# A change to a kernel

A Trainium2 kernel in Tile for eight cores. Each change is traced through the code before it is run; then its result is given, and at the end why.

## The inputs

From the reference program:

~~~python
D_MODEL = 1024
BATCH = 1
SEQ = 512
DEPTH = 2
N_HEADS_A = 8
D_COMP_A = 32
D_V_A = 2 * D_COMP_A
WIDTH_A = N_HEADS_A * D_V_A
ROPE_DIMS = D_COMP_A // 4
ROPE_THETA = 500000.0
Q_BLOCK = 128
WIDTH_B = 512
CONV_WIDTH = 31
N_GROUPS_C = 4
GROUP_C = 128
WIDTH_C = N_GROUPS_C * GROUP_C
N_BRANCH = 3
IN_WIDTH = 3 * WIDTH_A + 2 * WIDTH_B + WIDTH_C
D_FF = -(-8 * D_MODEL // (3 * 256)) * 256
EPS = 1e-6
kernel_name = 'hybrid_diffattn_conformer_fnet_gated'
_drawn_inputs = setup_float32
def setup_float32(seed: int = 0) -> dict:
    key = jax.random.key(0)
    ks = jax.random.split(key, 24)
    f32 = jnp.float32
    L, D = DEPTH, D_MODEL
    def nrm(k, shape, scale):
        return jax.random.normal(k, shape, f32) * scale
    return {
        'x': nrm(ks[0], (BATCH, SEQ, D), 1.0),
        'norm1_g': 1.0 + nrm(ks[1], (L, D), 0.02),
        'w_in': nrm(ks[2], (L, D, IN_WIDTH), D ** -0.5),
        'qnorm_g': 1.0 + nrm(ks[3], (L, D_COMP_A), 0.02),
        'knorm_g': 1.0 + nrm(ks[4], (L, D_COMP_A), 0.02),
        'lambda_q1': nrm(ks[5], (L, D_COMP_A), 0.1),
        'lambda_k1': nrm(ks[6], (L, D_COMP_A), 0.1),
        'lambda_q2': nrm(ks[7], (L, D_COMP_A), 0.1),
        'lambda_k2': nrm(ks[8], (L, D_COMP_A), 0.1),
        'subln_g': 1.0 + nrm(ks[9], (L, D_V_A), 0.02),
        'w_proj_a': nrm(ks[10], (L, WIDTH_A, D), WIDTH_A ** -0.5),
        'conv_w': nrm(ks[11], (L, CONV_WIDTH, WIDTH_B), CONV_WIDTH ** -0.5),
        'conv_b': nrm(ks[12], (L, WIDTH_B), 0.02),
        'conv_ln_g': 1.0 + nrm(ks[13], (L, WIDTH_B), 0.02),
        'conv_ln_b': nrm(ks[14], (L, WIDTH_B), 0.02),
        'w_proj_b': nrm(ks[15], (L, WIDTH_B, D), WIDTH_B ** -0.5),
        'w_proj_c': nrm(ks[16], (L, WIDTH_C, D), WIDTH_C ** -0.5),
        'w_gate': nrm(ks[17], (L, D, N_BRANCH * D), D ** -0.5),
        'b_gate': nrm(ks[18], (L, N_BRANCH * D), 0.02),
        'w_out': nrm(ks[19], (L, D, D), D ** -0.5),
        'norm2_g': 1.0 + nrm(ks[20], (L, D), 0.02),
        'w_ffn_in': nrm(ks[21], (L, D, 2 * D_FF), D ** -0.5),
        'w_ffn_out': nrm(ks[22], (L, D_FF, D), D_FF ** -0.5),
    }
def setup_float32(seed=0):
    import zlib
    import numpy as np
    out = dict(_drawn_inputs(seed))
    spreads = {}
    factors = {'qnorm_g': 4.694,
     'knorm_g': 6.361,
     'lambda_k2': 3.086,
     'subln_g': 4.676,
     'conv_b': 3.154,
     'conv_ln_g': 5.307,
     'conv_ln_b': 5.81,
     'b_gate': 8.0,
     'norm2_g': 3.223}
    for name, (base, spread) in spreads.items():
        noise = np.random.default_rng([zlib.crc32(name.encode()), seed]).standard_normal(out[name].shape)
        drawn = base * np.exp(spread * noise) if base else spread * noise
        out[name] = __import__('jax').numpy.asarray(drawn.astype(out[name].dtype))
    for name, factor in factors.items():
        out[name] = (out[name] * factor).astype(out[name].dtype)
    return out
def setup_inputs():
    return {k: jnp.asarray(v).astype(jnp.bfloat16) for k, v in setup_float32(0).items()}
~~~

## The kernel

This version passes the check below. Parts that the changes do not touch are left out, as marked.

~~~python
import math
import numpy as np
import ml_dtypes
import concourse.bass as bass
from concourse import mybir
AF = mybir.ActivationFunctionType
ALU = mybir.AluOpType
AX = mybir.AxisListType
BF = mybir.dt.bfloat16
F32 = mybir.dt.float32
I32 = mybir.dt.int32
EPS = 1e-6
# ... lines 13 to 15 left out
T = S // NC_
# ... lines 17 to 43 left out
def kernel(tc, ins, outs):
# ... lines 45 to 52 left out
    V, A, PE, GP = nc.vector, nc.scalar, nc.tensor, nc.gpsimd
    with tc.sbuf_pool(name="w", bufs=1) as wp, tc.sbuf_pool(name="wk", bufs=2) as wk, tc.sbuf_pool(name="w1", bufs=1) as w1, \
# ... lines 55 to 75 left out
        with tc.collective(replica_groups=G8, shared_outs=[t[:] for t in {id(t): t for t in rb.values()}.values()], sems=NSEM) as cc:
# ... lines 77 to 94 left out
            def load_win(l):
                w = W[l]["win"] = wp.tile([128, 8, 448], BF, name=f"win{l}", tag="win")
                wv = ins["w_in"][l].rearrange("(k p) f -> p k f", p=128)
                for i in range(5):
                    ld(out=w[:, :, 64 * i:64 * i + 64], in_=wv[:, :, bass.ds(pid * 64 + 512 * i, 64)])
                    if i == 1 and l == 0:
                        ld(out=xts[1][:], in_=xv[:, NB:2 * NB, :])
                        ld(out=cwt[:], in_=ins["conv_w"].rearrange("l t c -> (l t) c")[:, own64])
                        ld(out=rowq[:, 0:64], in_=ins["qnorm_g"].rearrange("l e -> (l e)").unsqueeze(0))
                        ld(out=rowq[:, 64:128], in_=ins["knorm_g"].rearrange("l e -> (l e)").unsqueeze(0))
# ... lines 105 to 160 left out
            ld(out=row[:, 0:128], in_=ins["subln_g"].rearrange("l e -> (l e)").unsqueeze(0))
            for i, n in enumerate(["lambda_q1", "lambda_k1", "lambda_q2", "lambda_k2"]):
                ld(out=row[:, 128 + 64 * i:192 + 64 * i], in_=ins[n].rearrange("l e -> (l e)").unsqueeze(0))
# ... lines 164 to 174 left out
            def run(g, n=10 ** 6):
                for _ in range(n):
                    if next(g, None) is None:
                        break
            def later(n, g):
                for _ in range(n):
                    yield 1
                yield from g
            def steps(g, n):
                for _ in range(n):
                    if next(g, None) is None:
                        return
                    yield 1
# ... lines 188 to 190 left out
            def par(*gens):
                gens = list(gens)
                while gens:
                    gens = [g for g in gens if next(g, None) is not None]
# ... lines 195 to 212 left out
            def spread(ps, h, b, P):
                for i in range(2):
                    PE.matmul(ps, h[:, i, b:b + 1].to_broadcast([128, P]), ident, start=(i == 0), stop=(i == 1))
            def bcast(h, n, dst):
                ps = sm_t([128, n * 128])
                for b in range(n):
                    spread(ps[:, b * 128:(b + 1) * 128], h, b, 128)
                A.activation(dst, ps[:], AF.Copy)
            warm = wk.tile([128, 1], F32, name="warm")
            V.memset(warm[:], 0.0)
            A.activation(warm[:], warm[:], AF.Exp)
            wz = wp.tile([128, 512], BF, name="wz")
            V.memset(wz[:], 0.0)
            def busy(ps, n):
                N = ps.shape[-1]
                for _ in range(n):
                    PE.matmul(ps, wz[:, 0:128], wz[:, 0:N], start=True, stop=True)
            psd = mm_t([128, 512])
            busy(psd[:], 8)
            psg = sm_t([128, 8], BF)
            PE.transpose(psg[:], smg[:], ident[0:8, 0:8])
            g1 = wp.tile([128, 8], F32, name="g1")
            V.tensor_copy(g1[:], psg[:])
            vxp = wp.tile([128, 4], F32, name="vxp")
            vx = wp.tile([128, 4], F32, name="vx0")
            rs0 = wp.tile([128, 4], F32, name="rs0")
            rbc0 = wp.tile([128, 512], F32, name="rbc0")
            wq_hi = w1.tile([128, 8, 128], BF, name="wq_hi")
            wq_lo = w1.tile([128, 8, 128], BF, name="wq_lo")
            w0 = W[0]["win"]
            def x_in(c):
                for h in range(2):
                    ps = at_t([128, 4, T], BF)
                    for k in range(4):
                        for b in range(NB):
                            PE.transpose(ps[:, k, b * 128:(b + 1) * 128], xts[c][:, b, (4 * h + k) * 128:(4 * h + k + 1) * 128], ident)
                    V.tensor_copy(rb["x3", c][:, 4 * h:4 * h + 4, :], ps[:])
            def x_g(c, ks):
                for k in ks:
                    if c or k > 5:
                        GP.tensor_scalar(rb["x2", 0, c][:, k, :], rb["x3", c][:, k, :], g1[:, k:k + 1], None, op0=ALU.mult)
                    else:
                        A.activation(rb["x2", 0, c][:, k, :], rb["x3", c][:, k, :], AF.Copy, scale=g1[:, k:k + 1])
            def x_stat(c, bs=range(NB)):
                for b in bs:
                    junk = wk.tile([128, 1024], BF, name="junk", tag="l1")
                    A.activation(junk[:], xts[c][:, b, :], AF.Square, accum_out=vxp[:, c * NB + b:c * NB + b + 1])
            def x_vx(c):
                V.tensor_scalar(vx[:, c * NB:(c + 1) * NB], vxp[:, c * NB:(c + 1) * NB], 1.0 / 1024, EPS, op0=ALU.mult, op1=ALU.add)
            def w_hilo(k):
                A.activation(wq_hi[:, k, :], w0[:, k, 0:128], AF.Copy, scale=g1[:, k:k + 1])
                if k in (3, 6):
                    wg_ = wk.tile([128, 128], F32, name="wg_")
                    GP.tensor_scalar(wg_[:], w0[:, k, 0:128], g1[:, k:k + 1], None, op0=ALU.mult)
                    GP.tensor_tensor(wq_lo[:, k, :], wg_[:], wq_hi[:, k, :], op=ALU.subtract)
                    return
                V.scalar_tensor_tensor(wq_lo[:, k, :], w0[:, k, 0:128], g1[:, k:k + 1], wq_hi[:, k, :], op0=ALU.mult, op1=ALU.subtract)
            gqk = wp.tile([128, 2, 4, 32], F32, name="gqk")
            def gqk_in():
# ... lines 272 to 279 stand in the diff
            sgt = wp.tile([128, 2, 64], F32, name="sgt")
            dgw = []
            def small_params():
                psm = sm_t([128, 32], BF)
                PE.transpose(psm[:], sm[:], ident[0:32, 0:32])
                V.tensor_copy(smT[:], psm[:])
                V.tensor_scalar(smh[:], psm[:], 0.5, None, op0=ALU.mult)
                V.tensor_copy(smT[0:64, 17:23], smT[64:128, 17:23])
                V.tensor_copy(smh[0:64, 17:23], smh[64:128, 17:23])
            taps = wp.tile([128, 2, 16], BF, name="taps")
            GP.memset(taps[64:128, :, 15:16], 0.0)
            def tap_params():
                pt = sm_t([128, 2, 31])
                for h in range(2):
                    PE.matmul(pt[64 * h:64 * h + 64].rearrange("p l t -> p (l t)"), cwt[:], ident[0:62, 0:62], start=True, stop=True)
                V.tensor_scalar(taps[0:64], pt[0:64, :, 0:31:2], 0.5, None, op0=ALU.mult)
                V.tensor_scalar(taps[64:128, :, 0:15], pt[64:128, :, 1:31:2], 0.5, None, op0=ALU.mult)
            def tap_diag(l):
                d = wp.tile([128, 16, 64], BF, name=f"dgw{l}")
                GP.tensor_tensor(d[:], eye2.unsqueeze(1).to_broadcast([128, 16, 64]),
                                 taps[:, l, :].unsqueeze(2).to_broadcast([128, 16, 64]), op=ALU.mult)
                dgw.append(d)
            def lam_params():
                prow = mm_t([128, 384])
                PE.matmul(prow[:], ones[0:1, :], row[:], start=True, stop=True)
                rowb = wk.tile([128, 384], F32, name="rowb", tag="l1")
                A.activation(rowb[:], prow[:], AF.Copy)
                yield 1
                lamp = wk.tile([128, 2, 64], F32, name="lamp")
                rl = rowb[:, 128:384].rearrange("p (i t e) -> p i t e", i=2, t=2)
                V.tensor_tensor(lamp[:], rl[:, :, 0], rl[:, :, 1], op=ALU.mult)
                lams = wk.tile([128, 4], F32, name="lams")
                V.tensor_reduce(lams[:], lamp[:].rearrange("p i (l e) -> p (i l) e", l=2), axis=AX.X, op=ALU.add)
                yield 1
                lame = wk.tile([128, 4], F32, name="lame")
                A.activation(lame[:], lams[:], AF.Exp)
                V.tensor_tensor(nlam[:], lame[:, 2:4], lame[:, 0:2], op=ALU.subtract)
                for l in range(2):
                    li = 0.8 - 0.6 * math.exp(-0.3 * l)
                    V.tensor_scalar(nlam[:, l:l + 1], nlam[:, l:l + 1], -li, None, op0=ALU.add)
                    V.tensor_scalar(sgt[:, l, :], rowb[:, 64 * l:64 * l + 64], 1.0 - li, None, op0=ALU.mult)
            xo = [wk.tile([128, T], F32, name=f"xo0_{c}", tag=f"xr{c}") for c in range(NC_)]
            def x_own():
# ... lines 323 to 325 left out
                for c in range(NC_):
                    A.activation(xo[c][:], ps[:, c * T:(c + 1) * T], AF.Copy)
# ... lines 328 to 331 left out
            rbc = [rbc0[:, c * T:(c + 1) * T] for c in range(NC_)]
# ... lines 333 to 345 left out
            def qk_sq(P1):
                sq = wk.tile([128, NB, 128], F32, name="qk_sq")
                A.activation(sq[:], P1[:], AF.Square)
                return sq
            def qk_chain(l, c, P1, sq, qk3):
# ... lines 351 to 355 left out
                def rope():
                    V.tensor_tensor(ra[:], t1[:, :, :, 0:8], cw[:, :, 0].unsqueeze(2).to_broadcast([128, NB, 4, 8]), op=ALU.mult)
                    yield 1
                    V.tensor_tensor(rb_[:], t1[:, :, :, 0:8], cw[:, :, 1].unsqueeze(2).to_broadcast([128, NB, 4, 8]), op=ALU.mult)
# ... lines 360 to 364 left out
                V.tensor_tensor(t1[:], P1[:].rearrange("p b (g e) -> p b g e", g=4),
                                gqk[:, l].unsqueeze(1).to_broadcast([128, NB, 4, 32]), op=ALU.mult)
# ... lines 367 to 374 left out
                V.scalar_tensor_tensor(ms[:], vxc[c].unsqueeze(2).to_broadcast([128, NB, 4]), EPS, ms[:], op0=ALU.mult, op1=ALU.add)
# ... lines 376 to 382 left out
                V.tensor_tensor(qf[:], t1[:].rearrange("p b g e -> p (b g) e"), rq[:].unsqueeze(2).to_broadcast([128, NB * 4, 32]), op=ALU.mult)
                yield 1
                qfv = qf[:].rearrange("p (b g) e -> p b g e", g=4)
                A.activation(qk3[:, :, :, 0:32], qfv, AF.Copy)
                A.activation(qk3[:, :, 0:2, 64:96], qfv[:, :, 0:2], AF.Copy)
                A.activation(qk3[:, :, 2:4, 32:64], qfv[:, :, 2:4], AF.Copy)
# ... lines 389 to 394 left out
            def tk(c, qk3):
                for t_, dstT in ((1, kT), (0, qT)):
                    pk = at_t([128, 2, T], BF)
                    for j in range(2):
                        for b in range(NB):
                            PE.transpose(pk[0:96, j, b * 128:(b + 1) * 128], qk3[:, b, 2 * t_ + j, :], ident)
                    if t_:
                        V.tensor_copy(dstT[0:96, :, c * T:(c + 1) * T], pk[0:96])
                    else:
                        A.activation(dstT[0:96, :, c * T:(c + 1) * T], pk[0:96], AF.Copy)
            def v_in(l, c):
                w, X = W[l], xin[c]
                Pv = mm_t([128, NB, 64])
                for b in range(NB):
                    for k in range(8):
                        PE.matmul(Pv[:, b, :], X[:, k, b * 128:(b + 1) * 128], w["win"][:, k, 128:192], start=(k == 0), stop=(k == 7))
                return Pv
            def v_post(c, Pv):
                V.tensor_tensor(vt[:, c * NB:(c + 1) * NB, 0:64], Pv[:], rsc[c].unsqueeze(2).to_broadcast([128, NB, 64]), op=ALU.mult)
            def glu_pe(l, c):
                w, X = W[l], xin[c]
                P3 = mm_t([128, T])
                for k in range(8):
                    PE.matmul(P3[:], w["win"][:, k, 192:320], X[:, k, :], start=(k == 0), stop=(k == 7))
                return P3
            def glu_a(c, P3):
                sg = wk.tile([128, T], F32, name="glu_s")
                V.tensor_tensor(sg[:], P3[:], rbc[c], op=ALU.mult)
                th = wk.tile([64, T], F32, name="glu_t")
                A.activation(th[:], sg[64:128, :], AF.Tanh, scale=0.5)
                return sg, th
            def glu_b(c, sg, th):
                V.scalar_tensor_tensor(gpad[0:64, 15 + c * T:15 + (c + 1) * T], th[:], 1.0, sg[0:64, :], op0=ALU.add, op1=ALU.mult)
                A.activation(gpad[64:128, 14 + c * T:14 + (c + 1) * T], gpad[0:64, 15 + c * T:15 + (c + 1) * T], AF.Copy)
            def four_in(l, c):
                four_act(c, four_pe(l, c))
            def four_pe(l, c, P2=None, bs=range(NB)):
                w, X = W[l], xin[c]
                P2 = P2 or mm_t([128, NB, 128])
                for b in bs:
                    for k in range(8):
                        PE.matmul(P2[:, b, :], X[:, k, b * 128:(b + 1) * 128], w["win"][:, k, 320:448], start=(k == 0), stop=(k == 7))
                return P2
            def four_act(c, P2):
                rs, b0 = rsc[c], c * NB
                for b in range(NB):
# ... lines 441 to 447 stand in the diff
                    yield 1
                cv = w1.tile([128, T], F32, name="cv")
                cvb = w1.tile([128, T], BF, name="cvb")
                cq = w1.tile([128, T], BF, name="cq")
                cbias = smT[:, 17 + l:18 + l]
                A.activation(cvb[:], P4[:], AF.Identity, bias=cbias)
                A.activation(cq[:], P4[:], AF.Square, bias=cbias)
                A.activation(cv[:], P4[:], AF.Identity, bias=cbias)
                cvs.append((cv, cvb, cq))
            def conv_stat(l, cvb, cq):
                pst = sm_t([128, NB, 2, 2])
                for b in range(NB):
                    f = slice(b * 128, b * 128 + 128)
                    PE.matmul(pst[:, b, 0, :], cvb[:, f], hsel, start=True, stop=True)
                    PE.matmul(pst[:, b, 1, :], cq[:, f], hsel, start=True, stop=True)
                cst = wk.tile([128, 8], F32, name="cst")
                li_ = V.tensor_copy(cst[:].rearrange("p (c b t) -> p c b t", c=2, b=NB), pst[:].rearrange("p b t c -> p c b t"))
                xchg(rb["cs", l][:], cst[:], repeat="R p f -> S p R f")
                held[:] = [li_]
                load_wfi(l)
                load_wfo(l)
            def fourier(l):
                P5 = mm_t([128, 512])
                for b in range(4):
                    PE.matmul(P5[:], ft[:, b, :], tab[:, b, :], start=(b == 0), stop=(b == 3))
                yield 1
                fab = w1.tile([128, 512], BF, name="fab")
                A.activation(fab[:], P5[:], AF.Copy)
                yield 1
                P6 = mm_t([128, 256])
                PE.matmul(P6[:], CcT, fab[:, 0:256], start=True, stop=False)
                PE.matmul(P6[:], nScT, fab[:, 256:512], start=False, stop=True)
                frp = wk.tile([128, 256], BF, name="frp")
                A.activation(frp[:], P6[:], AF.Copy)
                xchg(rb["fr", l][:], frp[:], repeat="R p f -> S p R f")
            def ln_chain(l):
                red = wk.tile([128, 8], F32, name="ln_red")
                V.tensor_reduce(red[:], rb["cs", l][:].rearrange("p r f -> p f r"), axis=AX.X, op=ALU.add)
                yield 1
                V.tensor_scalar(red[:], red[:], 1.0 / 512, None, op0=ALU.mult)
                yield 1
                rv = red[:].rearrange("p (b t) -> p b t", t=2)
                lv = wk.tile([128, 4], F32, name="ln_v")
                lrm = wk.tile([128, 8], F32, name="ln_m")
                V.tensor_tensor(lv[:], rv[:, :, 0], rv[:, :, 0], op=ALU.mult)
                yield 1
                V.tensor_tensor(lv[:], rv[:, :, 1], lv[:], op=ALU.subtract)
                yield 1
                V.tensor_scalar(lv[:], lv[:], 0.0, EPS, op0=ALU.max, op1=ALU.add)
                yield 1
                yield from rsqrt(lv[:], lrm[:, 0:4], 4)
                V.tensor_tensor(lrm[:, 4:8], rv[:, :, 0], lrm[:, 0:4], op=ALU.mult)
                yield 1
                yield from hilo(lnh, lrm[:], 8, 1.0)
            def ln_apply(l, cv):
                ps = sm_t([128, 2, T])
                for i in range(2):
                    for b in range(4):
                        spread(ps[64 * (b // 2):64 * (b // 2) + 64, i, (b % 2) * 128:(b % 2) * 128 + 128], lnh, 4 * i + b, 64)
                yn = w1.tile([128, T], F32, name="yn")
                V.tensor_tensor(yn[:], cv[:], ps[:, 0, :], op=ALU.mult)
                yield 1
                V.tensor_tensor(yn[:], yn[:], ps[:, 1, :], op=ALU.subtract)
                yield 1
                V.tensor_scalar(yn[:], yn[:], smh[:, 19 + l:20 + l], smh[:, 21 + l:22 + l], op0=ALU.mult, op1=ALU.add)
                yt = w1.tile([128, T], F32, name="yt")
                A.activation(yt[:], yn[:], AF.Tanh)
                yield 1
                for c in range(NC_):
                    p = slice(64 * c, 64 * c + 64)
                    V.scalar_tensor_tensor(pay_ab[c][64:128, :], yt[p, :], 1.0, yn[p, :], op0=ALU.add, op1=ALU.mult)
                    yield 1
            def attn_s(c, b, mx, pool):
                for j in range(2):
                    pS = pool([128, 512])
                    PE.matmul(pS[:], qT[0:96, j, (c * NB + b) * 128:(c * NB + b + 1) * 128], kT[0:96, j, :], start=True, stop=True)
                    V.tensor_reduce(mx[:, j, b:b + 1], pS[:], axis=AX.X, op=ALU.max)
                    yield 1
            def attn_m(c, mx):
                V.tensor_scalar(mxt[c][:, :, 0], mx[:].rearrange("p j b -> p (j b)"), -1.0, None, op0=ALU.mult)
                pq = sm_t([128, 2, T], BF)
                for j in range(2):
                    for b in range(NB):
                        PE.transpose(pq[96:128, j, b * 128:(b + 1) * 128], mxt[c][:, j * NB + b, :], ident)
                return pq
            def attn_r(c, pq):
                V.tensor_copy(qT[96:97, :, c * T:(c + 1) * T], pq[96:97])
            def attn_e(c, j, nb=0):
                pe_ = wk.tile([128, 4, T], BF, name=f"pexp{j}")
                for kp in range(2):
                    pT = at_t([128, 2, T])
                    if kp == 0:
                        busy(pT[:].rearrange("p a f -> p (a f)"), nb)
                    for i in range(2):
                        kb = 2 * kp + i
                        PE.matmul(pT[:, i, :], kT[0:97, j, kb * 128:(kb + 1) * 128], qT[0:97, j, c * T:(c + 1) * T], start=True, stop=True)
                    A.activation(pe_[:, 2 * kp:2 * kp + 2, :], pT[:], AF.Exp, scale=32 ** -0.5)
                return pe_
# ... lines 546 to 549 left out
            def attn_n(l, c, po, ab_):
# ... lines 551 to 556 left out
                V.tensor_tensor(aa[:], po[:, :, :, 0:64], rsm[:].unsqueeze(3).to_broadcast([128, NB, 2, 64]), op=ALU.mult)
# ... lines 558 to 563 left out
                for b in range(NB):
                    A.activation(asq[:, b, :], a0[:, b, :], AF.Square, accum_out=am[:, b:b + 1])
                a1 = wk.tile([128, NB, 64], F32, name="a1")
                V.tensor_tensor(a1[:], a0[:], sgt[:, l].unsqueeze(1).to_broadcast([128, NB, 64]), op=ALU.mult)
# ... lines 568 to 572 left out
                V.tensor_tensor(ab_[:], a1[:], ar[:].unsqueeze(2).to_broadcast([128, NB, 64]), op=ALU.mult)
# ... lines 574 to 581 left out
            def gate_pe(l, c, br, nb=0, po=False):
                P7 = ppo.tile([128, T], F32, name="po", tag="po") if po else at_t([128, T])
                busy(P7[:], nb)
# ... lines 585 to 587 left out
            def gate_post(l, c, br, P7):
                gz = wk.tile([128, T], F32, name="gz")
                V.tensor_tensor(gz[:], P7[:], rbc[c], op=ALU.mult)
                A.activation(gts[c][:, br, :], gz[:], AF.Tanh, scale=0.5, bias=smh[:, 11 + 3 * l + br:12 + 3 * l + br])
# ... lines 592 to 623 left out
            def wout(l, c, P8):
                for R in range(8):
                    PE.matmul(P8[:], W[l]["wo"][:, R, :], rb["mg", l, c][:, R, :], start=(R == 0), stop=(R == 7))
                xo2 = wk.tile([128, T], F32, name=f"xo2_{l}{c}", tag=f"xr{c}")
                V.scalar_tensor_tensor(xo2[:], P8[:], 0.5, xown[c], op0=ALU.mult, op1=ALU.add)
                x2p = wk.tile([128, T], BF, name="x2p")
                A.activation(x2p[:], xo2[:], AF.Copy, scale=smT[:, 9 + l:10 + l])
                xchg(rb["x2", l, c][:], x2p[:], repeat="R p f -> S p R f")
                return xo2
            def stat_sq(x):
                xsq = wk.tile([128, T], BF, name="xsq")
                A.activation(xsq[:], x, AF.Square)
# ... lines 636 to 653 left out
            def rstd_b(h, name):
                o = wp.tile([128, T], F32, name=f"rb_{name}")
                bcast(h, NB, o[:])
                return o
            def ffn_in(l, c, i, nb=0):
# ... lines 659 to 661 left out
                busy(pg[:].rearrange("p a f -> p (a f)"), nb)
# ... lines 663 to 667 left out
            def ffn_act(i, mid, pg, r2h):
# ... lines 669 to 672 left out
                A.activation(zt[0:M], zh[0:M], AF.Tanh)
# ... lines 674 to 678 left out
            def ffn_out(l, c, mid, last=[]):
                w = W[l]["wfo"]
                ao = wk.tile([128, 8, T] if l == 0 else [128, NB, 8, 128], BF, name=f"ao{l}", tag="ao")
                for q in range(4):
# ... lines 683 to 697 left out
                    else:
                        A.activation(o, pf[:], AF.Copy)
# ... lines 700 to 702 left out
                        xchg(rb["a2", l, c][:, :, b * 128:(b + 1) * 128], ao[:, b], rearrange="R p S f -> S p R f")
                if l == 0:
                    xchg(rb["a2", l, c][:], ao[:], rearrange="R p S f -> S p R f")
            def ffn_sum(l, c):
                l3 = mm_t([128, T])
                for R in range(8):
                    PE.matmul(l3[:], ident, rb["a2", l, c][:, R, :], start=(R == 0), stop=(R == 7))
                return l3
            def next_x(c, l3, r2h, xo2):
                l4 = wk.tile([128, T], F32, name="l4")
                V.scalar_tensor_tensor(l4[:], l3[:], 2.0, r2h[:], op0=ALU.mult, op1=ALU.mult)
                x3 = wk.tile([128, T], F32, name=f"x3o_{c}", tag=f"xr{c}")
                V.tensor_tensor(x3[:], l4[:], xo2[:], op=ALU.add)
                x3p = wk.tile([128, T], BF, name="x3p")
                i = A.activation(x3p[:], x3[:], AF.Copy, scale=smT[:, 8:9])
                xchg(rb["x3", c][:], x3p[:], repeat="R p f -> S p R f")
                return x3
            def tok_b(xo2):
                xb = wk.tile([128, T], BF, name="xb")
                A.activation(xb[:], xo2[:], AF.Copy)
                return xb
            def tok_x(xb):
                px = ppo.tile([128, NC_, NB, 128], BF, name="po", tag="po")
                for c in range(NC_):
                    for b in range(NB):
                        PE.transpose(px[:, c, b, :], xb[c][:, b * 128:(b + 1) * 128], ident)
                xk = wk.tile([128, NC_, NB, 128], F32, name="xtk", tag="rbx")
                A.activation(xk[:], px[:], AF.Copy)
                return [xk[:, c] for c in range(NC_)]
            def final(c, b, r2, xk):
                l3 = (at_t if b else mm_t)([128, 128])
                for R in range(8):
                    PE.matmul(l3[:], ident, rb["a2", 1, c][:, R, b * 128:(b + 1) * 128], start=(R == 0), stop=(R == 7))
                fo = wk.tile([128, 128], BF, name="fo")
                V.scalar_tensor_tensor(fo[:], l3[:], r2[:, b:b + 1], xk[:, b, :], op0=ALU.mult, op1=ALU.add)
                rfo = rb["mg", 1, c][:].rearrange("p r f -> p (r f)").rearrange("p (b r f) -> p b r f", b=NB, r=8)[:, b]
                xchg(rfo, fo[:], repeat="R p f -> S p R f")
                t0 = c * T + b * 128
                outs_q.append((t0, rfo))
            def flush(after=None):
                for t0, rfo in outs_q:
                    d = nc.sync.dma_start(out=out[0, t0:t0 + 128, :], in_=rfo.rearrange("p r f -> p (r f)"))
                    held[:] = [after] if after is not None else []
                    hold(d)
# ... lines 747 to 809 stand in the diff
                for i in (1, 2):
                    gate_post(l, *gs[i], P7[i])
                ya, yb = proj(l, 0)
                m0 = gated_ab(0, ya, yb)
                if l == 0:
                    gate_post(l, *gs[3], P7[3])
                merge(l, 0, m0, proj_c(l, 0))
                if l == 0:
                    run(gz(l, 1, [gate_pe(l, 1, br) for br in (1, 2)], 1))
                ya, yb = proj(l, 1)
                m0 = gated_ab(1, ya, yb)
                merge(l, 1, m0, proj_c(l, 1))
            def layer_tiles():
                return (w1.tile([128, 4, 128], BF, name="ft"), [w1.tile([128, T], BF, name=f"pay_ab{c}") for c in range(NC_)],
                        [w1.tile([128, 3, T], F32, name=f"gts{c}") for c in range(NC_)])
            def second_half(l):
                vr = [vr_t(f"{l}2{c}") for c in range(2)]
                xo2, sq = [], []
                P8 = [mm_t([128, T]) for c in range(2)]
                busy(P8[0][:], 4)
                xo2.append(wout(l, 0, P8[0]))
                sq.append(stat_sq(xo2[0][:]))
                busy(P8[1][:], 8)
                stat(sq[0], rb["s2", l, 0])
                xo2.append(wout(l, 1, P8[1]))
                sq.append(stat_sq(xo2[1][:]))
                xb = [tok_b(xo2[c]) for c in range(2)] if l else None
                mids = [wk.tile([128, 3, T], BF, name=f"mid{c}") for c in range(2)]
                pg0 = ffn_in(l, 0, 0, 2)
                run(rstd(rb["s2", l, 0], vr[0][0], vr[0][1], vr[0][2], 0.5))
                stat(sq[1], rb["s2", l, 1], at_t)
                if l == 0:
                    load_win(1)
                    load_wg(1)
                r2h = [rstd_b(vr[0][2], f"{l}20")]
                xk = tok_x(xb) if l else None
                r1 = rstd(rb["s2", l, 1], vr[1][0], vr[1][1], vr[1][2], 0.5)
                pg1 = ffn_in(l, 0, 1)
                A0 = [ffn_act(i, mids[0], pg, r2h[0]) for i, pg in ((0, pg0), (1, pg1))]
                run(A0[0], 1)
                par(A0[0], steps(r1, 2))
                pg2 = ffn_in(l, 0, 2)
                A0.append(ffn_act(2, mids[0], pg2, r2h[0]))
                run(A0[1], 1)
                run(r1, 3)
                par(A0[1], r1)
                run(A0[2], 1)
                r2h.append(rstd_b(vr[1][2], f"{l}21"))
                run(A0[2])
                pg0 = ffn_in(l, 1, 0)
                a0 = ffn_act(0, mids[1], pg0, r2h[1])
                run(a0, 1)
                fo = ffn_out(l, 0, mids[0])
                run(fo, 2)
                run(a0)
                run(fo)
                pg1 = ffn_in(l, 1, 1)
                pg2 = ffn_in(l, 1, 2)
                A1 = [ffn_act(1, mids[1], pg1, r2h[1]), ffn_act(2, mids[1], pg2, r2h[1])]
                if l:
                    run(A1[0], 2)
                    run(A1[1], 1)
                    run(A1[0])
                    final(0, 0, vr[0][1], xk[0])
                    run(A1[1])
                    final(0, 1, vr[0][1], xk[0])
                else:
                    par(A1[0], later(1, A1[1]))
                l3 = ffn_sum(l, 0) if l == 0 else None
                return xo2, vr, r2h, mids, xk, l3
            ft, pay_ab, gts = layer_tiles()
            x_in(0)
            x_stat(0, [0])
            for k in range(8):
# ... lines 884 to 936 stand in the diff
            fo = ffn_out(0, 1, mids[1])
            run(fo, 2)
            stat(stat_sq(x3[0][:]), rb["s3", 0])
            run(fo)
            xq = xin = [rb["x3", c][:] for c in range(2)]
            ft, pay_ab, gts = layer_tiles()
            vr3 = [vr_t(f"3{c}") for c in range(2)]
            vxc, rsc, rbc = [v[0][:] for v in vr3], [v[1][:] for v in vr3], []
            P1 = [qk_in(1, 0)]
            sq = [qk_sq(P1[0])]
            q3 = [q3_t(0), q3_t(1)]
            gl0 = glu_pe(1, 0)
            Pv0 = v_in(1, 0)
            rc = rstd(rb["s3", 0], *vr3[0], 1.0)
            run(rc, 2)
            qc = qk_chain(1, 0, P1[0], sq[0], q3[0])
            par(rc, steps(qc, 9))
            l3 = ffn_sum(0, 1)
            x3.append(next_x(1, l3, r2h[1], xo2[1]))
            sq3 = stat_sq(x3[1][:])
            rbc.append(rstd_b(vr3[0][2], "30")[:])
            run(qc, 3)
            four_in(1, 0)
            stat(sq3, rb["s3", 1])
            load_proj(1)
            load_wo(1)
            run(qc)
            P70 = [gate_pe(1, 0, 0)]
            tk(0, q3[0])
            P1.append(qk_in(1, 1))
            sq.append(qk_sq(P1[1]))
            rc = rstd(rb["s3", 1], *vr3[1], 1.0)
            run(rc, 2)
            qc = qk_chain(1, 1, P1[1], sq[1], q3[1])
            run(qc, 1)
            g0 = glu_a(0, gl0)
            run(gz(1, 0, P70))
            v_post(0, Pv0)
            glu_b(0, *g0)
            gl1 = glu_pe(1, 1)
            Pv1 = v_in(1, 1)
            P70 = [gate_pe(1, 0, br) for br in (1, 2)]
            par(rc, qc)
            rbc.append(rstd_b(vr3[1][2], "31")[:])
            four_in(1, 1)
            for br in (1, 2):
                gate_post(1, 0, br, P70[br - 1])
            g1_ = glu_a(1, gl1)
            tk(1, q3[1])
            xown = [x3[0][:], x3[1][:]]
            def fill1():
                v_post(1, Pv1)
            mixers(1, lambda: glu_b(1, *g1_), fill1)
# ... lines 990 to 995 left out
~~~

## The check

Each version is built for the chip and then run in the instruction-level simulator with its race detector on. The run must end, and the outputs must be finite and agree with the reference within bounds. A version can fail by a data race, a semaphore race, a deadlock, NaN or inf, wrong values, a read of memory that it has not written, or a refusal by the build. The simulator fills memory that was never written with NaN and refuses most reads of bytes that still belong to an earlier tile. Tile gives a tile its slot at its first write; tiles of one tag take their slots in the order in which the code first writes them, while other ready work may be reordered; a deadlock over slots is found when the kernel is built.

## Change 1, to the kernel above

~~~diff
--- before.py
+++ after.py
@@ -272,8 +272,8 @@
                 prow = sm_t([128, 128])
                 PE.matmul(prow[:], ones[0:1, :], rowq[:], start=True, stop=True)
                 for l in range(2):
-                    V.tensor_copy(gqk[:, l].rearrange("p (a b) e -> p a b e", a=2),
-                                  prow[:].rearrange("p (a l e) -> p l a e", a=2, l=2)[:, l].unsqueeze(2).to_broadcast([128, 2, 2, 32]))
+                    A.activation(gqk[:, l].rearrange("p (a b) e -> p a b e", a=2),
+                                 prow[:].rearrange("p (a l e) -> p l a e", a=2, l=2)[:, l].unsqueeze(2).to_broadcast([128, 2, 2, 32]), AF.Copy)
             smT = wp.tile([128, 32], F32, name="smT")
             smh = wp.tile([128, 32], F32, name="smh")
             nlam = wp.tile([128, 2], F32, name="nlam")
@@ -441,7 +441,6 @@
                     A.activation(ft[:, b0 + b, :], P2[:, b, :], AF.Copy, scale=rs[:, b:b + 1])
             def conv(l, cvs):
                 P4 = mm_t([128, T])
-                busy(P4[:], 3)
                 for j in range(16):
                     for c in range(2):
                         PE.matmul(P4[64 * c:64 * c + 64, :], dgw[l][:, j, :], gpad[:, 2 * j + c * T:2 * j + (c + 1) * T], start=(j == 0), stop=(j == 15))
@@ -747,63 +746,66 @@
                 outs_q.clear()
             outs_q = []
             lnh = wp.tile([128, 2, 8], BF, name="lnh")
-            def mixers(l, gl1, fill):
+            def mixers(l, gl1, fill, fill2=None):
                 mx = [wk.tile([128, 2, NB], F32, name=f"mx{c}") for c in range(2)]
                 run(attn_s(0, 0, mx[0], at_t))
                 gl1()
                 run(attn_s(0, 1, mx[0], at_t))
+                cvs = []
+                cg = conv(l, cvs)
+                if fill is None:
+                    run(cg, 3)
+                pq = attn_m(0, mx[0])
+                attn_r(0, pq)
                 if fill:
                     fill()
-                cvs = []
-                cg = conv(l, cvs)
-                run(cg, 9)
-                pq = attn_m(0, mx[0])
-                attn_r(0, pq)
+                run(cg, 3)
                 run(attn_s(1, 0, mx[1], at_t))
+                run(cg, 3)
+                pe0 = attn_e(0, 0)
+                if fill2:
+                    fill2()
+                run(cg, 3)
                 run(attn_s(1, 1, mx[1], at_t))
+                run(cg, 3)
+                pe1 = attn_e(0, 1)
                 run(cg)
                 cv, cvb, cq = cvs[0]
-                conv_stat(l, cvb, cq)
-                pe0 = attn_e(0, 0)
-                pq = attn_m(1, mx[1])
-                ln = ln_chain(l)
-                attn_r(1, pq)
-                run(ln, 6)
-                pe1 = attn_e(0, 1)
-                if l == 0:
-                    P2 = four_pe(l, 1, None, [0])
                 po0 = ppo.tile([128, NB, 2, 72], F32, name="po", tag="po")
                 attn_pv(0, 0, pe0, po0)
+                pq = attn_m(1, mx[1])
+                attn_r(1, pq)
                 pe0 = attn_e(1, 0)
                 attn_pv(0, 1, pe1, po0)
+                conv_stat(l, cvb, cq)
                 if l == 0:
-                    four_pe(l, 1, P2, [1])
+                    four_in(l, 0)
                 ab0 = wk.tile([128, NB, 64], BF, name="attb")
                 ab1 = wk.tile([128, NB, 64], BF, name="attb")
                 n0 = attn_n(l, 0, po0, ab0)
-                par(steps(n0, 5), ln)
+                run(n0, 5)
                 pe1 = attn_e(1, 1)
                 if l == 0:
-                    four_act(1, P2)
-                la = ln_apply(l, cv)
+                    four_in(l, 1)
+                ln = ln_chain(l)
+                run(n0, 3)
                 po1 = ppo.tile([128, NB, 2, 72], F32, name="po", tag="po")
-                run(n0, 3)
-                run(la, 1)
                 attn_pv(1, 0, pe0, po1)
                 attn_pv(1, 1, pe1, po1)
                 f6 = fourier(l)
                 run(f6, 1)
                 n1 = attn_n(l, 1, po1, ab1)
                 gs = [(0, 0), (0, 1), (0, 2), (1, 0)] if l == 0 else [(1, 0), (1, 1), (1, 2)]
-                par(n0, steps(la, 2), later(2, steps(n1, 4)))
+                par(n0, steps(ln, 6))
+                par(ln, steps(n1, 5))
                 attn_out(l, 0, ab0)
-                run(la, 1)
+                la = ln_apply(l, cv)
+                par(n1, steps(la, 4))
                 send_ab(l, 0)
                 P7 = [gate_pe(l, *gs[0])]
-                run(f6, 1)
                 run(f6)
                 P7 += [gate_pe(l, c, br, po=(i == 3)) for i, (c, br) in enumerate(gs) if i]
-                par(n1, la)
+                run(la)
                 gate_post(l, *gs[0], P7[0])
                 attn_out(l, 1, ab1)
                 send_ab(l, 1)
@@ -884,53 +886,46 @@
                 w_hilo(k)
             x_stat(0, [1])
             x_vx(0)
+            x_in(1)
             P1 = [qk_in(0, 0)]
             gqk_in()
-            x_in(1)
             h0 = hl_t(4)
             xr = chain(rsqrt(vx[:], rs0[:], 4), hilo(h0, rs0[:], 4, 1.0))
-            x_stat(1, [0])
             sq = [qk_sq(P1[0])]
-            x_stat(1, [1])
+            x_stat(1)
             x_g(0, range(6, 8))
             x_g(1, range(8))
             P1.append(qk_in(0, 1))
             sq.append(qk_sq(P1[1]))
-            x_g(0, range(6))
             q3 = [q3_t(0), q3_t(1)]
             qc = [qk_chain(0, 0, P1[0], sq[0], q3[0])]
-            run(qc[0], 6)
+            run(qc[0], 11)
             x_vx(1)
-            par(steps(qc[0], 6), xr)
+            run(qc[0], 1)
+            x_g(0, range(6))
             qc.append(qk_chain(0, 1, P1[1], sq[1], q3[1]))
-            run(qc[0], 1)
+            par(later(2, qc[0]), steps(qc[1], 5), later(2, steps(xr, 3)))
+            tk(0, q3[0])
+            par(qc[1], xr)
+            Pv0 = v_in(0, 0)
+            tk(1, q3[1])
+            v_post(0, Pv0)
             tap_params()
-            bcast(h0, 4, rbc0[:])
-            lam = lam_params()
-            run(lam, 1)
             tap_diag(0)
             tap_diag(1)
-            Pv0 = v_in(0, 0)
-            gl0 = glu_pe(0, 0)
+            bcast(h0, 4, rbc0[:])
+            g_ = {}
             def glu0():
-                g0 = glu_a(0, gl0)
-                yield 1
-                v_post(0, Pv0)
-                yield 1
-                glu_b(0, *g0)
-            par(qc[0], qc[1], later(4, steps(lam, 1)), later(9, glu0()))
-            tk(0, q3[0])
-            four_in(0, 0)
-            tk(1, q3[1])
-            small_params()
-            gl1 = glu_pe(0, 1)
-            g1_ = glu_a(1, gl1)
-            def glu1():
-                glu_b(1, *g1_)
+                gl = [glu_pe(0, 0), glu_pe(0, 1)]
+                g_[0] = glu_a(0, gl[0])
+                g_[1] = gl[1]
             def fill0():
                 v_post(1, v_in(0, 1))
-                run(lam)
-            mixers(0, glu1, fill0)
+                g1_ = glu_a(1, g_[1])
+                glu_b(0, *g_[0])
+                small_params()
+                glu_b(1, *g1_)
+            mixers(0, glu0, fill0, lambda: run(lam_params()))
             x_own()
             xo2, vr, r2h, mids, _, l3 = second_half(0)
             x3 = [next_x(0, l3, r2h[0], xo2[0])]
~~~

### Trace

**Step 1. The hunks in order.**
- `gqk_in`: two copies from `prow` (an sm PSUM tile) into `gqk` move from `V.tensor_copy` to `A.activation(..., AF.Copy)`. The views are the same, `[128, 2, 2, 32]`.
- `conv`: `busy(P4[:], 3)` goes. `P4` is an mm tile.
- `mixers`: gains `fill2`. The conv steps, `attn_m`, `attn_e`, `conv_stat`, `four_in`, `ln` and `la` are re-spaced. Tags touched: mm, sm, at, po, `pexp0/1`, `ft`, `lnh`, `pay_ab`.
- Prologue: `x_in(1)`, `x_stat(1)`, `x_g(0, range(6))`, `tap_params`, `bcast`, `v_in`, the `glu` calls, `small_params` and `lam_params` move. `glu0` becomes a plain function that hands tiles over through the dict `g_`.

**Step 2. Is the ScalarE copy legal?** The input is fp32 PSUM, the output fp32 SBUF, with a partition dim and three free dims; the zero step stands on a read. The Trainium skill's PSUM page lets ScalarE read any dtype at an element-aligned address, and here all is 4-byte. `prow` comes from one matmul with `start=True, stop=True`, so it is written whole. `gqk[:, l]` is written for l = 0 and 1 before the `t1` product in `qk_chain`, which is traced after `gqk_in()`. The same values land.

**Step 3. Does `P4` need the `busy` matmuls?** At j = 0, c = 0 writes `P4[0:64, :]` with `start=True`, and c = 1 writes `P4[64:128, :]` with `start=True`. By the skill's PSUM page a start clears the bank over the quadrants written: 0 and 1 for the first, 2 and 3 for the second. Neither clears the other's bits. At j = 1 to 15 each half accumulates, so after j = 15 all 128 partitions hold the sum. The removed block carried no result.

**Step 4. How far does `cg` go on each call?** `yield 1` stands in the j loop, so there is one yield per j. Both callers pass a fill, so `if fill is None` never runs. The four `run(cg, 3)` calls do j = 0–2, 3–5, 6–8 and 9–11. `run(cg)` does j = 12–15 and then the three activations and `cvs.append`. `cvs[0]` is read on the next line, after that.

**Step 5. Does layer 0's conv read `gpad` before it is written?** The first conv matmul is now issued at `run(cg, 3)` after `fill()`. `fill0` runs `glu_b(0, *g_[0])` and `glu_b(1, *g1_)`. `g_[0]` and `g_[1]` are set in `glu0`, which `gl1()` calls before `fill()`. Both chunks are therefore traced as written before j = 0 reads columns `0 + c*T` upward. The padding columns' writer is in a left-out line and is untouched. `dgw[0]` and `dgw[1]` are appended by `tap_diag` before `mixers`, after `tap_params` has filled `taps`. In layer 1, `glu_b(0, *g0)` precedes `mixers` and chunk 1 comes through `gl1()`.

**Step 6. Late parameters.** `smT` and `smh` are now written in `fill0`. Their first printed reads are `cbias` at the tail of conv, then `smh` in `ln_apply` and `gate_post`; all come later. `nlam` and `sgt` come from `run(lam_params())` in `fill2`, after `attn_e(0, 0)`; `run` drains the generator, including the loop after its last yield. Their reader, `attn_n`, starts later. `rbc0` is written by `bcast(h0, ...)` before `glu_a` reads `rbc[0]`.

**Step 7. The prologue chain.** `x_vx(0)` writes `vx[:, 0:NB]` before `qc[0]` runs. `x_vx(1)` needs `vxp` of chunk 1, which `x_stat(1)` has filled with its default `range(NB)`. `xr` reads all of `vx` but is first advanced in the `par` after `x_vx(1)`. That `par` drains `qc[0]`, and `tk(0, q3[0])` follows. `par(qc[1], xr)` drains both, and only then come `v_post(0, Pv0)` with `rs0` and `tk(1, q3[1])`. `x_g(0, range(6))` precedes `v_in(0, 0)`, and `x_g(0, range(6, 8))` stands earlier, so all eight k slices exist. `x_in(1)` precedes `x_g(1, ...)` and `qk_in(0, 1)`.

**Step 8. Can mm slots lock up?** In layer 0 the order of first writes is the two `P1`, `Pv0`, `glu_pe(0,0)`, `glu_pe(0,1)`, `Pv1`, `P4`, `prow` of lam, two `P2`, `P5`, `P6`. `glu_a(0)` reads the first glu tile before `v_in(0, 1)` writes, so only the second glu tile and `Pv1` are live; `v_post` frees the latter and `glu_a(1)` the former. `P4` is then held while `prow` comes and goes through `rowb`. Two slots are enough for this list from glu onward, and two are already needed for `P8`, a list of two live mm tiles. `P4` is evacuated before the `P2` tiles. In layer 1 `Pv1` is read in `fill1` before `P4`'s first write. No wait turns back on itself.

**Step 9. po, at and sm.** `po1` is traced after 5 + 3 steps of `n0`, as before. At layer 0 the fourth `gate_pe` takes po after `par(n1, steps(la, 4))` has drained `n1`, so `po1`'s readers precede it. `pq` of each `attn_m` is read by `attn_r` on the next line. `ps` of `ln_apply` is read in its first two steps; no printed sm user falls between. Each `attn_s` score tile is reduced at once. `pexp0` has two tiles under `bufs=2`, and so does `pexp1`.

**Step 10. Is `pay_ab[0]` full when sent?** `ln` gets 6 steps beside `n0` and is drained by `par(ln, steps(n1, 5))`, so `hilo` has written `lnh`. `la` step 1 is `spread` and the first product, step 2 the subtract, step 3 scale and tanh, step 4 the c = 0 write. `steps(la, 4)` reaches exactly that before `send_ab(l, 0)`. The attention side comes from `attn_out(l, 0, ab0)` after `n0` is drained by its `par`. Chunk 1 is written by `run(la)` before `send_ab(l, 1)`.

**Step 11. `ft` and exchange order.** Layer 0 calls `four_in(l, 0)` and `four_in(l, 1)` before `fourier` reads `ft[:, 0..3, :]`. The single `run(f6)` replaces one step plus a drain, after `send_ab(l, 0)` as before. The exchanges stay in the order cs, ab 0, fr, ab 1, and no core waits for cs before it has sent its own. The bodies of `xchg`, `held` and `send_ab` are left out.

**Step 12. Can a peer's x2 land over `xin` still being read?** A peer's `wout(0, c)` needs this core's merge of chunk c. That merge depends on its gates, on fr (both `four_in`), on cs (both glu) and on attention (`v_in`). All late readers of `xin[c]` are ancestors of it.

**Step 13. Weighing.** No step ended in a fault. The riskiest new access is conv's read of `gpad` right after the late glu; `glu_b(1, *g1_)` at the end of `fill0` closes it. Next is the four-step count before `send_ab(l, 0)`, closed by the yields of `ln_apply`. What remains is pool depth in left-out lines. The forecast is that the version should pass.

Verdict before the run: it passes the check (chance of passing: 90 in 100).

### Result

The version passed the check.

## Why change 1 passed

A near version read memory that it had not written, or went out of bounds:

~~~text
concourse.bass_interp.WorkerFailure: Worker process crashed during simulation: 1 (exit code 1), 2 (exit code 1), 3 (exit code 1), 4 (exit code 1), 5 (exit code 1), 6 (exit code 1), 7 (exit code 1), 8 (exit code 1)
Worker 1 raised RuntimeError: Attempt to read data for sbuf tensor ft_242 (id: 65) accessed memory that's uninitialized
(The other workers' errors are in this exception's `raised`, and on stderr.)
~~~

From that version to this one:

~~~diff
--- before.py
+++ after.py
@@ -779,4 +779,6 @@
                 attn_pv(0, 1, pe1, po0)
                 conv_stat(l, cvb, cq)
+                if l == 0:
+                    four_in(l, 0)
                 ab0 = wk.tile([128, NB, 64], BF, name="attb")
                 ab1 = wk.tile([128, NB, 64], BF, name="attb")
~~~

The rule comes from the message and the check: most reads of never-written SBUF are refused, the read of `ft` here among them. The weak place is `ft` in layer 0. `layer_tiles()` makes it with four block columns. `four_act` fills `ft[:, b0 + b, :]` with `b0 = c * NB`, so chunk 0 supplies blocks 0 and 1 and chunk 1 blocks 2 and 3. `fourier` reads all of them through `ft[:, b, :]` for `b in range(4)`.

The change removes the prologue's `four_in(0, 0)`, which protected blocks 0 and 1 in the passing kernel. It also replaces chunk 1's split `four_pe`/`four_act` in `mixers`. The version stays right because `mixers` now issues `four_in(l, 0)` under `if l == 0:` after `conv_stat`, and `four_in(l, 1)` after `attn_e(1, 1)`, both before `run(f6, 1)`. Layer 1 still calls `four_in` for both chunks before `mixers`.

The near version differs only by lacking `four_in(l, 0)`. All eight workers crashed; the error printed, worker 1's, names `ft_242` as uninitialized. The message gives no layer or reader; likely it is layer 0's first `fourier` matmul, on block 0. On a chip (not run) that read would take whatever bytes lay there.

The trace in hindsight. Step 11 decided it: it names both `four_in` calls as the writers of `ft[:, 0..3, :]` before `fourier`, which is what the near version lacked. Step 13 ranked `gpad` as the riskiest access instead; the near run shows `ft` was the place that broke.

One reason in step 8 is false: `P8` is not two live mm tiles, because `wout(l, 0, P8[0])` reads `P8[0]` before `busy(P8[1][:], 8)` first writes `P8[1]`, and a tile takes its slot only at its first write, so `P8` does not show that two slots are needed. The step's conclusion, that nothing locks up, is borne out by the pass. The recounts hold: four `run(cg, 3)` calls give j = 0 to 11, and `la`'s fourth step is the c = 0 write.

The pass settles the doubts over pool depth (steps 8 and 9). Steps 9 and 10 leaned on unseen parts of `attn_n` and `attn_out`, step 11 on `xchg`, and step 12 on the gate, merge and `x_own` lines that are left out.

To carry over. When a change moves a call that fills part of a tile out of a prologue into a shared routine, list each index range the reader takes and find, for every layer, the call that writes it before that read.
